# A change to a kernel

A Trainium2 kernel in raw Bass. Each change is traced through the code before it is run; then its result is given, and at the end why.

## The inputs

From the reference program:

~~~python
D_MODEL = 1024
BATCH = 1
SEQ = 256
DEPTH = 2
N_A = DEPTH // 2
N_B = DEPTH - N_A
D_FF = 2816
LRU_WIDTH = D_MODEL
LRU_BLOCKS = 4
LRU_BW = LRU_WIDTH // LRU_BLOCKS
CONV_W = 4
LRU_C = 8.0
N_HEADS = 16
HEAD_DIM = 64
D_ATTN = N_HEADS * HEAD_DIM
Q_BLOCK = 128
EPS = 1e-6
GRID_W = 64
CTX_LEN = 256
FOUR_GROUPS = 4
FOUR_GC = D_MODEL // 8
FOUR_WIDTH = FOUR_GROUPS * FOUR_GC
NA_HEADS = 8
NA_HEAD_DIM = D_MODEL // 16
NA_WIDTH = NA_HEADS * NA_HEAD_DIM
NA_WIN_ROWS = 8
NA_WIN_COLS = 16
POOL_SIZES = (2, 4, 8, 16)
POOL_GC = D_MODEL // len(POOL_SIZES)
MLP_HIDDEN = 4 * D_MODEL
N_MOD = 6
RMS_EPS = 1e-6
N_EVEN = (DEPTH + 1) // 2
N_ODD = DEPTH // 2
_drawn_inputs = setup_inputs
def setup_inputs(seed=0):
    out = dict(first_inputs(seed))
    for name, value in second_inputs(seed + 1).items():
        if name != "x":
            out[name + "_2"] = value
    return out
def setup_inputs(seed=0):
    import zlib
    import numpy as np
    out = dict(_drawn_inputs(seed))
    spreads = {}
    factors = {'ffn1_norm': 8.0,
     'mix_norm': 4.568,
     'a_b_r': 8.0,
     'a_b_i': 8.0,
     'kv_norm': 5.112,
     'k_norm': 8.0,
     'q_norm': 8.0,
     'ffn2_norm': 8.0,
     'norm1_g_2': 7.466,
     'norm2_g_2': 14.7,
     'q_norm_g_2': 24.853,
     'k_norm_g_2': 8.0,
     'rpb_2': 64.0,
     'pool_scale_2': 28.168}
    for name, (base, spread) in spreads.items():
        noise = np.random.default_rng([zlib.crc32(name.encode()), seed]).standard_normal(out[name].shape)
        drawn = base * np.exp(spread * noise) if base else spread * noise
        out[name] = __import__('jax').numpy.asarray(drawn.astype(out[name].dtype))
    for name, factor in factors.items():
        out[name] = (out[name] * factor).astype(out[name].dtype)
    return out
~~~

## The kernel

This version passes the check below. Parts that the changes do not touch are left out, as marked.

~~~python
from contextlib import ExitStack
import numpy as np
from concourse import bass, mybir
F32 = mybir.dt.float32
F32R = mybir.dt.float32r
ALU = mybir.AluOpType
ACT = mybir.ActivationFunctionType
AX_X = mybir.AxisListType.X
P = 128
D = 1024
T = 256
NC = D // P
FF = 2816
FFS = FF // P
MLP = 4096
MLS = MLP // P // 2
# ... lines 17 to 21 left out
UNIT = 1024
RING = 8
AHEAD = 6
LAG = 2
OPS_AT = 4160
GROUPS = [(0, 0), (0, 1), (0, 4), (0, 5), (0, 2), (0, 3), (0, 6), (0, 7), (0, 8), (0, 9), (0, 10), (0, 11)]
GROUPS += [(1, _n) for _n in range(12)]
HOME = {"ffn0": range(0, 4), "ffn1": range(4, 8), "ffn2": range(8, 13), "ffn3": range(13, 18), "mlp0": range(18, 22),
# ... lines 30 to 54 left out
UNITS = _n
assert UNITS % RING == 0
def unit_at(name, kind, j):
    return AT[name] + ORDER[name].index((kind, j))
# ... lines 59 to 86 left out
CC = {"ident": 0, "ones": 128, "tri": 256, "stick": 384, "colmask": 768}
# ... lines 88 to 94 left out
OPS = {n: i for i, n in enumerate("ffn0 mix0 y ffn1 kv ffn2 mix1 att ffn3 even mixed mlp0 pool mlp1".split())}
ACC = {n: i for i, n in enumerate("ffn0 rec gate wout ffn1 k v ffn2 q wo ffn3 k2 fq2 v2 woe mlp0 pool mlp1".split())}
RD = {n: i for i, n in enumerate("ffn0 rec gate wout ffn1 k v ffn2 wo ffn3 k2 fq2 v2 woe mlp0 pool mlp1".split())}
NORMS = "start ffn0 wout ffn1 ctx ffn2 wo ffn3 woe pool".split()
NRM = {n: i for i, n in enumerate(NORMS)}
NORM_BANK = {n: 0 for n in ("start", "wout", "ctx", "wo", "ffn3", "woe", "pool")}
PE_SUMS = ["ffn3"]
POOL_SUMS = {"ctx": 0}
DVE_SUMS = {n: i for i, n in enumerate(n for n in NORMS if n not in PE_SUMS and n not in POOL_SUMS)}
ROOTS = {n: i for i, n in enumerate(n for n in NORMS if n != "ffn2")}
TS = T + 2
KCOL = 300
POOL_REACH = [1, 2, 4, 8]
CTX_FROM = 10
ATT_PUMP = [AT["wo"] + 4, AT["wo"] + 6] + [AT["ffn3"] + _g for _g in range(6)]
# ... lines 110 to 122 stand in the diff
        self.params_in = sem("params_in")
        self.consts_in = sem("consts_in")
        self.mixer_consts_in = sem("mixer_consts_in")
# ... lines 126 to 133 left out
        self.unit_used = sem("unit_used")
        self.operand_hi = sem("operand_hi")
        self.operand_ready = sem("operand_ready")
        self.acc_ready = sem("acc_ready")
# ... lines 138 to 145 left out
        self.up_ready = sem("up_ready")
        self.up_scaled = sem("up_scaled")
        self.up_copied = sem("up_copied")
# ... lines 149 to 158 stand in the diff
        self.shift_hi = sem("shift_hi")
        self.shift_lo = sem("shift_lo")
        self.hid_f32 = sem("hid_f32")
        self.first_down = sem("first_down")
        self.hid_hi_ready = sem("hid_hi_ready")
        self.hid_ready = sem("hid_ready")
# ... lines 165 to 262 left out
def build(nc, stream, x_in, ctx_in, small, consts, late, poolmat, tab, out):
    with ExitStack() as es:
        def sb(name, cols, dt=F32):
            return es.enter_context(nc.sbuf_tensor(name, [P, cols], dt))
        raw = sb("raw", RING * UNIT)
        w_hi = sb("w_hi", RING * UNIT, F32R)
        w_lo = sb("w_lo", RING * UNIT, F32R)
        x_t = sb("x", NC * T)
        hid_hi_t = sb("hid_hi", 2 * 512, F32R)
        hid_lo_t = sb("hid_lo", 2 * 512, F32R)
        u_t = sb("u", OPS_AT + NC * 2 * T, F32R)
        rstd = sb("rstd", T)
        nrm = sb("nrm", 1024)
        prm = sb("prm", NSMALL)
        cst = sb("cst", NCONST)
        mod_t = sb("mod", 2 * NMOD * NC * 2)
        tiny = sb("tiny", NC * len(TY))
# ... lines 280 to 286 stand in the diff
        u_all = u_t[:, 0:4 * NC * T].rearrange("p (k t) -> p k t", k=NC)
        u_both, u_hi = u_all[:, :, 0:2 * T], u_all[:, :, T:3 * T]
        u_hif = u_t[:, 0:4 * NC * T].bitcast(F32).rearrange("p (k t) -> p k t", k=NC)[:, :, T:3 * T]
        m_ops = u_t[:, 0:OPS_AT].rearrange("p (k t) -> p k t", k=NC)
        m_hi, m_lo = m_ops[:, :, 0:TS], m_ops[:, :, TS + 2:2 * TS + 2]
# ... lines 292 to 300 stand in the diff
        hid_lo = hid_lo_t[:, :].rearrange("p (s t) -> p s t", s=2)
        hid_hif = hid_hi_t[:, :].bitcast(F32).rearrange("p (s t) -> p s t", s=2)
        ff_hi = hid_hi_t[:, :].rearrange("p (s t) -> p s t", s=4)
# ... lines 304 to 307 left out
        whole = [buf5[:, 0:UNIT], buf5[:, UNIT:2 * UNIT]]
# ... lines 309 to 322 left out
        ident, ones, tri = (cst[:, CC[n]:CC[n] + P] for n in ("ident", "ones", "tri"))
# ... lines 324 to 331 left out
        def part(l, n, k=None, c=0):
            if k is None:
                return mod[:, l, NC * n:NC * (n + 1), c]
            return mod[:, l, NC * n + k, c:c + 1]
# ... lines 336 to 339 left out
        def half(b):
            return slice(b * 512, (b + 1) * 512)
        def bank2(b):
            return psum[:, b, :].rearrange("p (k t) -> p k t", k=2)
        def over2(row):
            return row.unsqueeze(1).broadcast_to([P, 2, T])
        def sem(name):
            return es.enter_context(nc.semaphore(name))
        S = Signals(sem)
        raw_landed = [sem(f"raw_landed{n}") for n in range(RING // 2)]
# ... lines 350 to 352 left out
        def _(sp):
            sp.dma_start(prm[:, :], small).then_inc(S.params_in, 16)
            def load(pair, src, i=0):
                slot = pair % (RING // 2)
                sp.dma_start(raw[:, 2 * slot * UNIT:2 * (slot + 1) * UNIT], src).then_inc(raw_landed[slot], 16)
            for pair in range(RING // 2):
# ... lines 359 to 362 left out
                if pair == 1:
                    sp.dma_start(cst[:, 0:CC["tri"]], consts[:, 0:CC["tri"]]).then_inc(S.consts_in, 16)
            with sp.Fori(1, UNITS // RING) as i:
                for slot in range(RING // 2):
                    sp.wait_ge(S.lo_ready, RING * i + 2 * slot + 2 - RING)
# ... lines 368 to 370 left out
        def _(pool):
            gp = nc.gpsimd
            def sum_squares(n):
                m = POOL_SUMS[NORMS[n]]
                for b in range(1, 4):
# ... lines 376 to 379 left out
                    gp.tensor_tensor(a, a, buf[4][:, half(b)], ALU.add).then_inc(S.pool_sum, 1)
# ... lines 381 to 401 left out
            for n, name in enumerate(NORMS):
                if name == "ffn0":
                    sum_groups("ffn0")
# ... lines 405 to 407 left out
                    sum_groups("ffn1")
                if name == "woe":
                    sum_groups("ffn2")
                    sum_groups("ffn3")
                    pool.wait_ge(S.acc_ready, 4 * ACC["ffn3"] + 4)
# ... lines 413 to 419 left out
                    sum_groups("mlp0")
                if name in POOL_SUMS:
                    sum_squares(n)
            sum_groups("mlp1")
        @block.scalar
        def _(act):
            sc = nc.scalar
            nxt = [0]
            def split_hi(c):
# ... lines 429 to 431 left out
                act.wait_ge(raw_landed[slot // 2], 16 * (c // RING + 1))
                before = [n for n in range(c - RING, -1, -RING) if n not in MOD_UNIT and n not in WHOLE]
                if before:
                    act.wait_ge(S.unit_used, SPLIT[before[0]] + 1)
                u = slice(slot * UNIT, (slot + 1) * UNIT)
                sc.activation(w_hi[:, u], raw[:, u], ACT.Copy).then_inc(S.hi_ready, 1)
# ... lines 438 to 451 left out
            def square(n, src, b):
                if b == 0 and n:
                    act.wait_ge(S.ms_psum, n)
                sc.activation(buf[4][:, half(b)], src[:, half(b)], ACT.Square).then_inc(S.sq_ready, 1)
# ... lines 456 to 474 left out
                root(name)
            def normed_operand(n, shift):
                for k in range(NC):
# ... lines 478 to 483 stand in the diff
                    if j >= PLAIN:
                        act.wait_ge(S.up_ready, h0 + j + 1)
                        sc.activation(low_sums, psum[:, UP_BANK[j]:UP_BANK[j] + 2, 0:T], ACT.Copy).then_inc(S.up_copied, 1)
                    act.wait_ge(S.up_scaled, h0 + j + 1)
                    sc.activation(sil, t2[:, 0:T], ACT.Silu).then_inc(S.gated, 1)
                    pump_one(ahead)
                    act.wait_ge(S.hid_f32, h0 + j + 1)
                    sc.activation(ff_hi[:, j % 4, :], h32[:, 0:T], ACT.Copy).then_inc(S.hid_hi_ready, 1)
                for j in range(FFS - 2):
                    hidden(j, unit_at(name, "down", j) if j >= 2 else 0)
                    pump_to(c0 + RING + j if j < 2 else unit_at(name, "down", j))
                    if name == "ffn2" and CTX_FROM <= j < CTX_FROM + NC:
# ... lines 496 to 514 left out
            def sqrelu(name):
                c0, h0, m = AT[name], STEPS[name], int(name == "mlp1")
                assert nxt[0] == c0 + AHEAD + 2
                last = min(end_of(name) + 4, UNITS)
                def pumped(j):
                    return min(unit_at(name, "up", j + 1) + 1 + RING + int(MODS_AT[name][j + 1] > 0), last - 1 - 2 * (j == MLS - 2)) if j + 1 < MLS else last - 1
                def relu(j):
                    act.wait_ge(S.up_scaled, h0 + j + 1)
# ... lines 523 to 527 left out
                def copy_sums(j):
                    act.wait_ge(S.up_ready, h0 + j + 1)
                    bank = 4 + 2 * (j % 2)
                    sc.activation(mlp_sums, psum[:, bank:bank + 2, T:2 * T], ACT.Copy).then_inc(S.up_copied, 1)
                def hi(j):
                    act.wait_ge(S.hid_f32, h0 + j + 1)
                    if j == 2:
                        act.wait_ge(S.first_down, m + 1)
                    sc.activation(hid_hi[:, j % 2, :], h32, ACT.Copy).then_inc(S.hid_hi_ready, 1)
# ... lines 537 to 545 stand in the diff
                pump_to(c0 + RING - 1)
                relu(2)
                hi(1)
                pump_to(c0 + 9)
                hi(2)
                pump_to(pumped(2))
                for j in range(3, MLS):
# ... lines 553 to 562 stand in the diff
                            both_hi(k)
                    if name == "mlp0" and j == 8:
                        sc.activation(ps_hi, part(1, 0).unsqueeze(2).broadcast_to([P, NC, 2]), ACT.Copy)\
                          .then_inc(S.pool_shift_hi, 1)
# ... lines 567 to 590 left out
            act.wait_ge(S.mod_summed, HOME["ffn0"][-1] + 1)
# ... lines 592 to 602 left out
            def r_gate(n):
# ... lines 604 to 606 left out
                for k in (2 * n, 2 * n + 1):
                    sc.activation(r[:, k, :], bank2(n)[:, k % 2, :], ACT.Tanh, bias=ty("brh", k), scale=0.5).then_inc(S.r_read, 1)
            def i_gate(n):
                act.wait_ge(S.i_ready, n + 1)
                for k in (2 * n, 2 * n + 1):
                    sc.activation(ig[:, k, :], bank2(n)[:, k % 2, :], ACT.Tanh, bias=ty("bih", k), scale=0.5).then_inc(S.i_read, 1)
            def r_tanh(n):
                if n == 0:
                    act.wait_ge(S.ms_psum, NRM["ffn0"] + 1)
# ... lines 616 to 622 left out
            def mult_root(b):
                act.wait_ge(S.lru_m2, b + 1)
                sc.activation(buf[4][:, half(b)], buf[4][:, half(b)], ACT.Sqrt).then_inc(S.lru_sqrt, 1)
            def gelu(b):
                act.wait_ge(S.acc_read, 4 * RD["gate"] + b + 1)
                sc.activation(buf[1][:, half(b)], buf[1][:, half(b)], ACT.Gelu_apprx_tanh).then_inc(S.gelu_done, 1)
# ... lines 629 to 778 left out
            for m in range(4):
                act.wait_ge(S.k2_turned, m + 1)
                sc.activation(buf[1][:, half(m)], psum[:, 4 + m, :], ACT.Identity, scale=col("kg2")).then_inc(S.k2_out, 1)
            pump_to(AT["v2"] + 2)
            for tt in range(2):
                act.wait_ge(S.acc_ready, 4 * ACC["fq2"] + tt + 1)
                sc.activation(buf[4][:, half(tt)], psum[:, tt, :], ACT.Copy).then_inc(S.f_out, 1)
# ... lines 786 to 792 left out
            def mixed_hi(g):
# ... lines 794 to 796 left out
                sc.activation(hid_hi[:, g % 2, 0:T], psum[:, 6, 0:T], ACT.Copy).then_inc(S.mixed_hi, 1)
            def four_hi(g):
                act.wait_ge(S.dft3, g + 1)
                sc.activation(u_hi[:, g, 0:T], psum[:, 7, 0:T], ACT.Copy).then_inc(S.operand_hi, 1)
            dft1_out(0)
            pump_to(AT["woe"])
            for b in range(2):
                act.wait_ge(S.acc_read, 4 * RD["fq2"] + 2 * b + 2)
                sc.activation(buf[0][:, half(b)], buf[0][:, half(2 + b)], ACT.Square).then_inc(S.q2_sq, 1)
# ... lines 806 to 821 left out
            for b in range(2):
                sc.activation(buf[0][:, half(2 + b)], psum[:, 4 + b, :], ACT.Identity, scale=col("qg2")).then_inc(S.q2_out, 1)
# ... lines 824 to 829 left out
            def na_turn(i):
# ... lines 831 to 835 left out
                sc.activation(dst, psum[:, 6, :].rearrange("p (k q) -> p k q", k=4), ACT.Copy).then_inc(S.na_tout, 1)
            def na_hi(m):
                act.wait_ge(S.na_o, m + 1)
                sc.activation(u_hi[:, 4 + m, 0:T], bank2(7)[:, m % 2, :], ACT.Copy).then_inc(S.operand_hi, 1)
            na_exp(0)
            na_exp(1)
            for kt in range(2):
                act.wait_ge(S.acc_ready, 4 * ACC["v2"] + kt + 1)
                sc.activation(buf[3][:, half(kt)], psum[:, kt, :], ACT.Copy).then_inc(S.v2_out, 1)
# ... lines 845 to 855 left out
            pump_to(AT["mlp0"] + AHEAD - 1)
            act.wait_ge(S.acc_ready, 4 * ACC["woe"] + 1)
            shift_operand(0)
# ... lines 859 to 866 stand in the diff
            sc.preload_act_table_set("sqrt_and_others")
            act.wait_ge(S.mod_biased, 1)
            pump_to(AT["mlp1"] + 3)
            for b in range(4):
                mlp_hi("mlp0", "H1", b)
                if b == 0:
                    shift_operand(1)
                sc.activation(buf[4][:, half(b)], x_t[:, half(b)], ACT.Square).then_inc(S.tok_sq, 1)
            pump_to(AT["mlp1"] + 4)
            for h in range(2):
                act.wait_ge(S.shift_rows, h + 1)
                sc.activation(buf[1][:, half(h)], psum[:, 2 + h, :], ACT.Copy).then_inc(S.shift_copied, 1)
# ... lines 879 to 889 left out
            for b in range(4):
                act.wait_ge(S.acc_read, 4 * RD["mlp1"] + b + 1)
                act.dma_start(out[:, half(b)], x_t[:, half(b)]).then_inc(S.out_done, 16)
        @block.vector
        def _(dve):
# ... lines 895 to 901 left out
            def split_lo(c):
# ... lines 903 to 906 left out
                if c in WHOLE:
                    dve.wait_ge(raw_landed[c % RING // 2], 16 * (c // RING + 1))
# ... lines 909 to 911 left out
                ve.tensor_tensor(w_lo[:, u], raw[:, u], w_hi[:, u].bitcast(F32), ALU.subtract).then_inc(S.lo_ready, 1)
# ... lines 913 to 921 left out
            def modulate(c, g, q):
                dve.wait_ge(raw_landed[(c % RING) // 2], 16 * (c // RING + 1))
# ... lines 924 to 937 left out
                first = macs[0]
                if ctx:
                    mac_done(accumulate(ctx_acc[n], w[0], 2 * q, 1))
                dve.wait_ge(S.mod_mac, first)
                ins = accumulate(acc, w[1], 2 * q + 1, 0)
                if ctx:
                    mac_done(ins)
                    dve.wait_ge(S.mod_mac, first + 1)
# ... lines 946 to 1062 left out
            def swiglu(name):
                c0, h0 = AT[name], STEPS[name]
                def hidden(j, between=0):
                    dve.wait_ge(S.up_ready, h0 + j + 1)
                    b, both = UP_BANK[j], t2.rearrange("p (k t) -> p k t", k=2)
                    if j < PLAIN:
                        ve.tensor_tensor(both, bank2(b), over2(rstd[:, :]), ALU.mult).then_inc(S.up_scaled, 1)
                    else:
# ... lines 1071 to 1074 left out
                        ve.tensor_tensor(both, both, over2(rstd[:, :]), ALU.mult).then_inc(S.up_scaled, 1)
                    pump_one(between)
                    dve.wait_ge(S.gated, h0 + j + 1)
                    ve.tensor_tensor(h32[:, 0:T], sil, t2[:, T:2 * T], ALU.mult).then_inc(S.hid_f32, 1)
                    pump_one(between)
                    dve.wait_ge(S.hid_hi_ready, h0 + j + 1)
                    ve.tensor_tensor(ff_lo[:, j % 4, :], h32[:, 0:T], ff_hif[:, j % 4, :], ALU.subtract)\
                      .then_inc(S.hid_ready, 1)
# ... lines 1083 to 1091 left out
            def context_operand(k):
# ... lines 1093 to 1096 left out
                if k:
                    dve.wait_ge(S.ctx_hi, k)
                    ve.scalar_tensor_tensor(u_lo(k - 1, T), cx[:, k - 1, :], part(0, 0, k - 1, 1),
                                            u_hif[:, k - 1, T:2 * T], ALU.add, ALU.subtract).then_inc(S.ctx_lo, 1)
            def add_bias(l, at, end, c=0):
                link(ve.tensor_tensor(mod[:, l, at:end, c], mod[:, l, at:end, c],
                                      prm[:, COL["bmod"] + 48 * l + at:COL["bmod"] + 48 * l + end], ALU.add))
            def modulation_in(last):
                dve.wait_ge(S.mod_in, 16 * (last + 1))
            def scale_gain(dst, l, n, gain, c=0):
                link(ve.scalar_tensor_tensor(ty(dst, n=NC), part(l, n, c=c), 1.0, col(gain, n=NC), ALU.add, ALU.mult))
            def sqrelu(name):
                c0, h0, m = AT[name], STEPS[name], int(name == "mlp1")
                gain = "H2" if m else "G2"
                assert nxt[0] == c0 + (AHEAD + 2 if name == "mlp0" else AHEAD)
                last = min(end_of(name) + 4, UNITS)
                def pumped(j):
                    return min(unit_at(name, "up", j + 1) + 1 + RING, last - 1 - 2 * (j == MLS - 2)) if j + 1 < MLS else last - 1
                def scaled(j, dst, shift, bank):
                    dve.wait_ge(S.up_ready, h0 + j + 1)
                    ve.tensor_copy(ty(shift, n=2).unsqueeze(2), psum[:, bank:bank + 2, T:T + 1])
                    ve.tensor_tensor(dst.rearrange("p (k t) -> p k t", k=2), psum[:, bank:bank + 2, 0:T],
                                     over2(rstd[:, :]), ALU.mult).then_inc(S.up_scaled, 1)
                def added(j):
                    bank = 4 + 2 * (j % 2)
                    dve.wait_ge(S.up_copied, 4 * (FFS - PLAIN) + m * (MLS - WIDE) + j - WIDE + 1)
                    ve.tensor_tensor(t2.rearrange("p (k t) -> p k t", k=2), psum[:, bank:bank + 2, 0:T], mlp_sums, ALU.add)\
                      .then_inc(S.up_scaled, 1)
                def squared(j):
                    if j in (1, 2):
                        dve.wait_ge(S.hid_ready, h0 + j)
# ... lines 1128 to 1131 left out
                    else:
                        dve.wait_ge(S.up_scaled, h0 + j + 1)
                        ve.scalar_tensor_tensor(h32, t2, 0.0, t2, ALU.max, ALU.mult).then_inc(S.hid_f32, 1)
                def low(j):
                    dve.wait_ge(S.hid_hi_ready, h0 + j + 1)
                    ve.tensor_tensor(hid_lo[:, j % 2, :], h32, hid_hif[:, j % 2, :], ALU.subtract).then_inc(S.hid_ready, 1)
                v = ck(buf[3])
                def both_full(k):
                    ve.scalar_tensor_tensor(v[:, k, :], x[:, k, :], ty(gain, k), rstd[:, :], ALU.mult, ALU.mult).then_inc(S.both_full, 1)
                def both_lo(k):
# ... lines 1142 to 1150 stand in the diff
                pump_to(c0 + AHEAD)
                low(0)
                scaled(2, third, "s_third", 2)
                pump_to(c0 + RING - 1)
                squared(1)
                pump_to(c0 + RING)
# ... lines 1157 to 1159 left out
                pump_to(c0 + 2 + RING)
                low(2)
                pump_to(pumped(2))
                for j in range(3, MLS):
# ... lines 1164 to 1167 left out
                    if 3 < j < MLS - 2:
                        pump_one(pumped(j))
                    squared(j)
                    if 3 < j < MLS - 2:
                        pump_one(pumped(j))
                    low(j)
                    if 3 < j < 8:
                        for k in (2 * j - 8, 2 * j - 7):
                            both_lo(k)
# ... lines 1177 to 1185 stand in the diff
                        ve.tensor_tensor(ps_lo, part(1, 0).unsqueeze(2).broadcast_to([P, NC, 2]), ps_hif, ALU.subtract).then_inc(S.pool_shift_lo, 1)
            dve.wait_ge(S.params_in, 16)
            link(ve.tensor_scalar(ty("relu", n=NC), col("lam", n=NC), -1.0, 0.0, ALU.mult, ALU.max))
            link(ve.tensor_scalar(ty("q", n=NC), col("lam", n=NC), 0.0, None, ALU.max))
            link(ve.tensor_tensor(ty("negabs", n=NC), ty("relu", n=NC), ty("q", n=NC), ALU.add))
            ve.tensor_scalar(ty("negabs", n=NC), ty("negabs", n=NC), -1.0, None, ALU.mult).then_inc(S.lam_abs, 1)
            ve.tensor_scalar(ty("brh", n=NC), col("br", n=NC), 0.5, None, ALU.mult).then_inc(S.lam_ready, 1)
# ... lines 1193 to 1195 left out
            gain_operand_lo("ffn0", "ffn1_0", 0, 4)
            pump_to(1)
            gain_operand_lo("ffn0", "ffn1_0", 4)
# ... lines 1199 to 1215 left out
            def xc_lo(b):
                dve.wait_ge(S.xc_hi, b + 1)
                ve.tensor_tensor(u_lo(slice(2 * b, 2 * b + 2), T), xc[:, 2 * b:2 * b + 2, :],
                                 u_hif[:, 2 * b:2 * b + 2, T:2 * T], ALU.subtract).then_inc(S.xc_lo, 1)
# ... lines 1220 to 1258 left out
            def y_lo(b):
                dve.wait_ge(S.operand_hi, NC * OPS["y"] + 2 * b + 2)
                ve.tensor_tensor(u_lo(slice(2 * b, 2 * b + 2)), ck(buf[1])[:, 2 * b:2 * b + 2, :],
                                 u_hif[:, 2 * b:2 * b + 2, 0:T], ALU.subtract).then_inc(S.operand_ready, 4 if b == 1 else 2)
# ... lines 1263 to 1521 left out
            for kt in range(2, 4):
                acc_ready("v2", kt)
                ve.tensor_copy(buf[3][:, half(kt)], psum[:, kt, :]).then_inc(S.acc_read, 2)
# ... lines 1525 to 1588 left out
            mlp_operand("mlp1", "H2", 0)
            pool_x(1)
            scale_z(3)
            mlp_operand("mlp1", "H2", 1)
            pool_x(2)
            mlp_operand("mlp1", "H2", 2)
            pool_x(3)
            add_squares("pool", 0)
            add_squares("pool", 1)
            mlp_operand("mlp1", "H2", 3)
            add_squares("pool", 2)
            add_squares("pool", 3)
# ... lines 1601 to 1608 stand in the diff
            te = nc.tensor
            def unit_ready(c, i=0):
                pe.wait_ge(S.lo_ready, RING * i + c + 1)
# ... lines 1612 to 1615 left out
            def norm_sum(name):
# ... lines 1617 to 1628 left out
                if n == 0:
                    pe.wait_ge(S.consts_in, 16)
# ... lines 1631 to 1634 left out
            def product(dst, c, at, hi, lo, first, last, begins=None):
# ... lines 1636 to 1638 left out
                if done:
                    ins.then_inc(S.unit_used, done)
# ... lines 1641 to 1644 left out
            def all_k(c, i, dst, w=T):
                unit_ready(c, i)
                for k in range(NC):
                    hi, lo = (u_hi[:, k, 0:T], u_lo(k)) if w == T else (m_hi[:, k, 0:w], m_lo[:, k, 0:w])
                    ins = product(dst, c, k * P, hi, lo, k == 0, k == NC - 1)
                return ins
            def by_chunk(c, op, dsts, done, w=T, shared=True, between=None):
                unit_ready(c + len(dsts) - 1)
                for k in range(NC):
                    operand(op, k)
                    hi, lo = (u_hi[:, k, 0:T], u_lo(k)) if w == T else (m_hi[:, k, 0:w], m_lo[:, k, 0:w])
                    for s in range(len(dsts)):
                        ins = product(dsts[s], c + s, k * P, hi, lo,
                                      k == 0 and (s % 2 == 0 or not shared), k == NC - 1,
                                      begins=int(k == (NC - 1 if s else 2 if between else 0)))
# ... lines 1660 to 1664 left out
            def one_k(c, i, hi, lo, b0, first, last, free=None):
                unit_ready(c, i)
                for n in range(NC):
                    if free and n % 2 == 0:
                        free(n // 2)
                    ins = product(bank2(b0 + n // 2)[:, n % 2, :], c, n * P, hi, lo, first and n % 2 == 0, last)
                    if last and n % 2:
                        ins.then_inc(S.acc_ready, 1)
                return ins
# ... lines 1674 to 1680 left out
            def diagonal_block(c, n, b0, t0, done, begins=None):
                if n % 2 == 0:
                    unit_ready(c)
                for kk in range(2):
                    for mo in range(2):
                        k = 2 * n + kk
                        ins = product(bank2(b0 + n)[:, mo, :], c, ((n % 2) * 4 + kk * 2 + mo) * P,
                                      u_hi[:, k, t0:t0 + T], u_lo(k, t0), kk == 0 and mo == 0, kk == 1,
                                      begins=None if begins is None else begins * (kk == 0 and mo == 0))
                ins.then_inc(done, 1)
            def up(c, i, j, bank, h0):
                if not isinstance(j, int) or j > 2:
                    pe.wait_ge(S.up_scaled, h0 + j - 1)
                all_k(c, i, bank2(bank)[:, 0, :])
                all_k(c + 1, i, bank2(bank)[:, 1, :]).then_inc(S.up_ready, 1)
            def wide_hi(c, i, bank, both=u_both):
                at = (c % RING) * UNIT
                pe.wait_ge(S.hi_ready, (RING - 2) * i + SPLIT[c])
                for k in range(NC):
                    ins = te.matmul(bank2(bank), w_hi[:, at + k * P:at + (k + 1) * P], both[:, k, :], start=k == 0, stop=False,
                                    skip_group_check=True)
                    if k == 0:
                        first = ins
                return first
            def wide_lo(c, i, bank, at_half=1, hi=u_hi):
                at = (c % RING) * UNIT
                unit_ready(c, i)
                for k in range(NC):
                    ins = te.matmul(bank2(bank)[:, at_half, :], w_lo[:, at + k * P:at + (k + 1) * P], hi[:, k, 0:T], start=False,
                                    stop=k == NC - 1, skip_group_check=True)
                    if k == 0:
                        first = ins
                return first, ins
            def wide_up(c, i, j, bank, h0, a0):
                if not isinstance(j, int) or j > PLAIN + 1:
                    pe.wait_ge(S.up_added, a0 + j - PLAIN - 1)
                else:
                    pe.wait_ge(S.up_scaled, h0 + j - 1)
                wide_hi(c, i, bank).then_inc(S.unit_used, 1)
                wide_hi(c + 1, i, bank + 1)
                wide_lo(c, i, bank)
                first, last = wide_lo(c + 1, i, bank + 1)
# ... lines 1723 to 1728 stand in the diff
                    pe.wait_ge(S.hid_ready, h0 + j + 1)
                    one_k(c, i, ff_hi[:, slot, :], ff_lo[:, slot, :], 0, first, last)
                first = [bank2(UP_BANK[j])[:, n, :] for j in range(2) for n in range(2)]
                if name == "ffn0":
                    by_chunk(c0, name, first[:1], S.up_ready)
                    all_k(c0 + 1, 0, first[1]).then_inc(S.up_ready, 1)
                    up(c0 + 2, 0, 1, UP_BANK[1], h0)
                else:
                    by_chunk(c0, name, first, S.up_ready)
                norm_sum(norm)
                free()
                up(unit_at(name, "up", 2), 0, 2, UP_BANK[2], h0)
                up(unit_at(name, "up", 3), 0, 2, UP_BANK[3], h0)
# ... lines 1742 to 1754 left out
            def sqrelu(name, norm, between=None):
                c0, h0, m = AT[name], STEPS[name], int(name == "mlp1")
                def up_pair(j):
                    c, bank = unit_at(name, "up", j), 4 + 2 * (j % 2) if j != 2 else 2
                    if j > 2:
                        pe.wait_ge(S.up_scaled, h0 + max(j - 1, 3))
                    if j >= WIDE:
                        if j == WIDE:
                            pe.wait_ge(S.both_lo, NC * (m + 1))
                        wide_hi(c, 0, bank, m_both).then_inc(S.unit_used, 1)
                        wide_hi(c + 1, 0, bank + 1, m_both)
                        wide_lo(c, 0, bank, 0, m_both)
                        began, done = wide_lo(c + 1, 0, bank + 1, 0, m_both)
                        began.then_inc(S.unit_used, 1)
                        done.then_inc(S.up_ready, 1)
                        begun[0] = c + 1
# ... lines 1771 to 1818 stand in the diff
                pe.wait_ge(S.shift_lo, 1 if name == "mlp0" else 2)
                by_chunk(c0, name, [psum[:, 4 + n, 0:TS] for n in range(3)], S.up_ready, TS, False, between)
                norm_sum(norm)
                all_k(c0 + 3, 0, psum[:, 7, 0:TS], w=TS).then_inc(S.up_ready, 1)
                up_pair(2)
# ... lines 1824 to 1836 stand in the diff
            def gate_chunk(k, done):
                unit_ready(GATE_UNITS[k])
                for n in range(NC):
                    ins = product(bank2(4 + n // 2)[:, n % 2, :], GATE_UNITS[k], n * P, u_hi[:, k, 0:T], u_lo(k),
                                  k == 0 and n % 2 == 0, k == NC - 1, begins=done * (n == 0))
# ... lines 1842 to 1881 left out
            def token_product(dst, c, at, k, tt, first, last, t0=0):
                w, t = slice((c % RING) * UNIT + at, (c % RING) * UNIT + at + 512), slice(t0 + tt * P, t0 + (tt + 1) * P)
                ins = te.matmul(dst, u_hi[:, k, t], w_hi[:, w], start=first, stop=False)
                if begun[0] != c:
                    ins.then_inc(S.unit_used, 1)
# ... lines 1887 to 1901 left out
            def scale_columns():
                pe.wait_ge(S.kv_scale, 1)
                for m, src in enumerate((rstd[:, 0:P], rstd[:, P:T], ms[:, 0:P], ms[:, P:T])):
                    ins = te.matmul(psum[:, 7, KCOL + 2 * m:KCOL + 2 * m + 2], src, ident[:, 0:2], start=m == 0, stop=True,
                                    skip_group_check=True)
# ... lines 1907 to 1963 left out
            def sums_after(g):
# ... lines 1965 to 1972 left out
                te.matmul(psum[:, 5, 0:T].rearrange("p (h c) -> p h c", h=2), tri, s[:, :, T:STICK], start=True, stop=True,
                          skip_group_check=True).then_inc(S.cum_ready, 1)
# ... lines 1975 to 2211 left out
            def pool_shift(g):
                for kk in range(2):
                    k = 2 * g + kk
                    hi, lo = (u[:, k, 0:1].broadcast_to([P, P]) for u in (ps_hi, ps_lo))
# ... lines 2216 to 2220 left out
            def token_sums():
                pe.wait_ge(S.tok_ssq, 1)
                for qt in range(2):
                    ins = te.matmul(psum[:, 0, 2 * qt:2 * qt + 2], buf[4][:, qt * P:(qt + 1) * P], ones[:, 0:2], start=qt == 0, stop=True,
                                    skip_group_check=True)
                ins.then_inc(S.tok_psum, 1)
            def pool_tokens(g):
# ... lines 2228 to 2231 left out
                for mo in range(2):
                    for qt in range(2):
                        lo, hi = (P - reach, T) if qt else (0, P + reach)
# ... lines 2235 to 2251 left out
def weight_stream(w):
# ... lines 2253 to 2259 left out
    def halves(m):
# ... lines 2261 to 2314 left out
def shape_constants():
# ... lines 2316 to 2335 left out
    for g in range(4):
        w = 2 << g
        lo, hi = np.clip(t - w // 2, 0, T), np.clip(t + w - w // 2, 0, T)
# ... lines 2339 to 2370 left out
~~~

## The check

Each version is built for the chip and then run in the instruction-level simulator with its race detector on. The run must end, and the outputs must be finite and agree with the reference within bounds. A version can fail by a data race, a semaphore race, a deadlock, NaN or inf, wrong values, a read of memory that it has not written, or a refusal by the build. The simulator fills memory that was never written with NaN and refuses most reads of bytes that still belong to an earlier tile.

## Change 1, to the kernel above

~~~diff
--- before.py
+++ after.py
@@ -110,13 +110,15 @@
 ATT_LO = [AT["wo"] + _n for _n in (2, 2, 3, 5, 7, 9, 11, 13)]
 PLAIN = 4
 WIDE = 9
-TOKENS = MLS - 2
+TOKENS = MLS - 1
 UP_BANK = [4, 5, 7, 6] + [4 + 2 * (_j % 2) for _j in range(PLAIN, FFS)]
 NA_PUMP = [AT["woe"] + _n for _n in (4, 5, 6, 7, 8, 9, 9, 10)]
 GATE_UNITS = [AT["gates"] + _n for _n in (0, 1, 2, 4, 8, 9, 10, 11)]
 R_UNITS = [AT["gates"] + _n for _n in (3, 6)]
 I_UNITS = [AT["gates"] + _n for _n in (5, 7)]
 FFN_AT = {f"ffn{_n}": _n for _n in range(4)}
+TURN_ORDER = (0, 2, 1, 3)
+TURN_AT = {"mlp0": 0, "mlp1": 1}
 STEPS = {"ffn0": 0, "ffn1": FFS, "ffn2": 2 * FFS, "ffn3": 3 * FFS, "mlp0": 4 * FFS, "mlp1": 4 * FFS + MLS}
 class Signals:
     def __init__(self, sem):
@@ -149,10 +151,10 @@
         self.both_full = sem("both_full")
         self.both_hi = sem("both_hi")
         self.both_lo = sem("both_lo")
-        self.ident_ready = sem("ident_ready")
         self.tok_sums = sem("tok_sums")
-        self.sums_hi = sem("sums_hi")
-        self.sums_lo = sem("sums_lo")
+        self.sums_copied = sem("sums_copied")
+        self.turned = sem("turned")
+        self.turned_added = sem("turned_added")
         self.up_added = sem("up_added")
         self.gated = sem("gated")
         self.relu_done = sem("relu_done")
@@ -280,7 +282,6 @@
         buf = [sb(f"buf{n}", 2048) for n in range(5)]
         buf5 = sb("buf5", NC * (T + CONV - 1))
         mod_row = sb("mod_row", 512)
-        ident_r = sb("ident_r", P, F32R)
         pool_sh = sb("pool_sh", 4 * NC, F32R)
         psum = es.enter_context(nc.psum_tensor("psum", [P, 8, 512], F32))
         x = x_t[:, :].rearrange("p (k t) -> p k t", k=NC)
@@ -292,9 +293,8 @@
         m_hif = u_t[:, 0:OPS_AT].bitcast(F32).rearrange("p (k t) -> p k t", k=NC)[:, :, 0:TS]
         m_both = u_t[:, OPS_AT:].rearrange("p (k t) -> p k t", k=NC)
         m_bothf = u_t[:, OPS_AT:].bitcast(F32).rearrange("p (k t) -> p k t", k=NC)
-        sums = u_t[:, 0:8 * 512].rearrange("p (k t) -> p k t", k=8)
-        sum_hi, sum_lo = sums[:, 0:4, :], sums[:, 4:8, :]
-        sum_hif = u_t[:, 0:4 * 512].bitcast(F32).rearrange("p (k t) -> p k t", k=4)
+        tok_home = {"ffn0": buf[2][:, :].rearrange("p (k t) -> p k t", k=4), "ffn1": buf[2][:, :].rearrange("p (k t) -> p k t", k=4), "ffn2": buf[3][:, :].rearrange("p (k t) -> p k t", k=4), "ffn3": buf[2][:, :].rearrange("p (k t) -> p k t", k=4),
+                    "mlp0": buf[1][:, :].rearrange("p (k t) -> p k t", k=4), "mlp1": buf[1][:, :].rearrange("p (k t) -> p k t", k=4)}
         ps_hi, ps_lo = (pool_sh[:, 2 * NC * n:2 * NC * (n + 1)].rearrange("p (k t) -> p k t", k=NC) for n in range(2))
         ps_hif = pool_sh[:, 0:2 * NC].bitcast(F32).rearrange("p (k t) -> p k t", k=NC)
         hid_hi = hid_hi_t[:, :].rearrange("p (s t) -> p s t", s=2)
@@ -478,6 +478,10 @@
                     act.wait_ge(S.full_ready, NC * n + k + 1)
                     sc.activation(u_hi[:, k, 0:T], ck(buf[3])[:, k, :], ACT.Identity, bias=shift(k))\
                       .then_inc(S.operand_hi, 1)
+            def copy_tokens(name, i):
+                b = TURN_ORDER[i]
+                act.wait_ge(S.tok_sums, 4 * TURN_AT[name] + i + 1)
+                sc.activation(tok_home[name][:, b, :], psum[:, b, :], ACT.Copy).then_inc(S.sums_copied, 1)
             def swiglu(name):
                 c0, h0 = AT[name], STEPS[name]
                 def hidden(j, ahead=0):
@@ -537,9 +541,6 @@
                 def both_hi(k):
                     act.wait_ge(S.both_full, NC * m + k + 1)
                     sc.activation(m_both[:, k, 0:T], ck(buf[3])[:, k, :], ACT.Identity, bias=part(m, 3, k)).then_inc(S.both_hi, 1)
-                def token_sums_hi(b):
-                    act.wait_ge(S.tok_sums, 4 * m + b + 1)
-                    sc.activation(sum_hi[:, b, :], psum[:, b, :], ACT.Copy).then_inc(S.sums_hi, 1)
                 relu(0)
                 relu(1)
                 hi(0)
@@ -553,10 +554,12 @@
                     (relu if j < WIDE else copy_sums)(j)
                     if j < MLS - 2:
                         pump_one(pumped(j))
+                    if j == MLS - 1:
+                        copy_tokens(name, 0)
                     hi(j)
-                    if j == MLS - 2:
-                        for b in range(4):
-                            token_sums_hi(b)
+                    if j == MLS - 1:
+                        for i in range(1, 4):
+                            copy_tokens(name, i)
                     pump_to(pumped(j))
                     if j < 7:
                         for k in (2 * j - 6, 2 * j - 5):
@@ -859,8 +862,6 @@
             for b in range(4):
                 mlp_operand("woe", "G2", b)
             pump_to(AT["mlp0"] + AHEAD + 1)
-            act.wait_ge(S.consts_in, 16)
-            sc.activation(ident_r[:, :], ident, ACT.Copy).then_inc(S.ident_ready, 1)
             root("woe")
             sqrelu("mlp0")
             pump_to(AT["mlp1"] + 2)
@@ -1142,9 +1143,6 @@
                     dve.wait_ge(S.both_hi, NC * m + k + 1)
                     ve.scalar_tensor_tensor(m_both[:, k, T:2 * T], v[:, k, :], part(m, 3, k), m_bothf[:, k, 0:T], ALU.add, ALU.subtract)\
                       .then_inc(S.both_lo, 1)
-                def token_sums_lo(b):
-                    dve.wait_ge(S.sums_hi, 4 * m + b + 1)
-                    ve.tensor_tensor(sum_lo[:, b, :], psum[:, b, :], sum_hif[:, b, :], ALU.subtract).then_inc(S.sums_lo, 1)
                 scaled(0, t2, "s", 4)
                 scaled(1, t_one, "s_one", 6)
                 squared(0)
@@ -1177,9 +1175,16 @@
                     if j < 7:
                         for k in (2 * j - 6, 2 * j - 5):
                             both_full(k)
-                    if j == MLS - 2:
+                    if j == MLS - 1:
+                        if m:
+                            modulation_in(HOME["mlp1"][-1])
+                            add_bias(1, 40, 48)
                         for b in range(4):
-                            token_sums_lo(b)
+                            dve.wait_ge(S.turned, 4 * TURN_AT[name] + b + 1)
+                            for k in (2 * b, 2 * b + 1):
+                                ins = ve.scalar_tensor_tensor(x[:, k, :], bank2(4 + b)[:, k % 2, :], part(m, 5, k), x[:, k, :],
+                                                              ALU.mult, ALU.add)
+                            ins.then_inc(S.turned_added, 1)
                     pump_to(pumped(j))
                     if name == "mlp0" and j == 9:
                         dve.wait_ge(S.pool_shift_hi, 1)
@@ -1601,8 +1606,6 @@
             pump_to(AT["mlp1"] + 5)
             rms("pool")
             sqrelu("mlp1")
-            modulation_in(HOME["mlp1"][-1])
-            add_bias(1, 40, 48)
             update_x("mlp1", lambda k: part(1, 5, k))
         @block.tensor
         def _(pe):
@@ -1723,6 +1726,26 @@
                 first.then_inc(S.unit_used, 1)
                 last.then_inc(S.up_ready, 1)
                 begun[0] = c + 1
+            def token_products(b, c, hi, lo, first, last, begins):
+                w = slice((c % RING) * UNIT + (b % 2) * 512, (c % RING) * UNIT + (b % 2 + 1) * 512)
+                t = slice((b // 2) * P, (b // 2 + 1) * P)
+                ins = te.matmul(psum[:, b, :], hi[:, t], w_hi[:, w], start=first, stop=False, skip_group_check=True)
+                if begins:
+                    ins.then_inc(S.unit_used, 1)
+                te.matmul(psum[:, b, :], lo[:, t], w_hi[:, w], start=False, stop=False, skip_group_check=True)
+                return te.matmul(psum[:, b, :], hi[:, t], w_lo[:, w], start=False, stop=last, skip_group_check=True)
+            def turn_tokens(name, evacuated, count):
+                for n in range(NC):
+                    if n % 4 == 0:
+                        pe.wait_ge(S.sums_copied, 4 * TURN_AT[name] + 2 + n // 2)
+                        pe.wait_ge(evacuated, count - 1 + n // 4)
+                    for tt in range(2):
+                        ins = te.transpose(psum[:, 4 + n // 2, (n % 2) * T + tt * P:(n % 2) * T + (tt + 1) * P],
+                                           tok_home[name][:, 2 * tt + n // 4, (n % 4) * P:(n % 4 + 1) * P], ident)
+                    if n % 2:
+                        ins.then_inc(S.turned, 1)
+            def turned_read(name):
+                pe.wait_ge(S.turned_added, 4 * TURN_AT[name] + 4)
             def swiglu(name, norm, free=lambda: None):
                 c0, h0, a0 = AT[name], STEPS[name], FFN_AT[name] * (FFS - PLAIN)
                 def down(j, slot, c, i=0, first=False, last=False):
@@ -1771,48 +1794,30 @@
                         return
                     all_k(c, 0, psum[:, bank, 0:TS], w=TS)
                     all_k(c + 1, 0, psum[:, bank + 1, 0:TS], w=TS).then_inc(S.up_ready, 1)
-                def token_products(c, n, par, b, first, last, begins):
-                    tt, w = b // 2, slice((c % RING) * UNIT + (b % 2) * 512, (c % RING) * UNIT + (b % 2 + 1) * 512)
-                    t = slice(n * T + tt * P, n * T + (tt + 1) * P)
-                    ins = te.matmul(psum[:, b, :], hid_hi[:, par, t], w_hi[:, w], start=first, stop=False, skip_group_check=True)
-                    if begins:
-                        ins.then_inc(S.unit_used, 1)
-                    te.matmul(psum[:, b, :], hid_lo[:, par, t], w_hi[:, w], start=False, stop=False, skip_group_check=True)
-                    return te.matmul(psum[:, b, :], hid_hi[:, par, t], w_lo[:, w], start=False, stop=last, skip_group_check=True)
                 def down_tokens(j):
                     c, par = unit_at(name, "down", j), j % 2
                     pe.wait_ge(S.hid_ready, h0 + j + 1)
+                    halves = [(hid_hi[:, par, n * T:(n + 1) * T], hid_lo[:, par, n * T:(n + 1) * T]) for n in range(2)]
                     if j < TOKENS - 1:
                         for n in range(2):
                             unit_ready(c + n)
                             for b in range(4):
                                 if j == 0 and n == 0:
                                     third_read(b)
-                                ins = token_products(c + n, n, par, b, j == 0 and n == 0, False, b == 0)
+                                ins = token_products(b, c + n, *halves[n], j == 0 and n == 0, False, b == 0)
                         if j == 0:
                             ins.then_inc(S.first_down, 1)
                     else:
                         unit_ready(c + 1)
-                        for b in range(4):
-                            token_products(c, 0, par, b, False, False, b == 0)
-                            token_products(c + 1, 1, par, b, False, True, b == 3).then_inc(S.tok_sums, 1)
+                        for b in TURN_ORDER:
+                            token_products(b, c, *halves[0], False, False, b == 0)
+                            token_products(b, c + 1, *halves[1], False, True, b == 3).then_inc(S.tok_sums, 1)
                     begun[0] = c + 1
-                def down(j, first=False, last=False):
-                    c, par = unit_at(name, "down", j), j % 2
-                    pe.wait_ge(S.hid_ready, h0 + j + 1)
+                def down_last():
+                    c, par = unit_at(name, "down", MLS - 1), (MLS - 1) % 2
+                    pe.wait_ge(S.hid_ready, h0 + MLS)
                     for n in range(2):
-                        one_k(c + n, 0, hid_hi[:, par, n * T:(n + 1) * T], hid_lo[:, par, n * T:(n + 1) * T], 0,
-                              first and n == 0, last and n == 1, sums_read if first and n == 0 else None)
-                def sums_read(b):
-                    pe.wait_ge(S.sums_lo, 4 * m + b + 1)
-                def turn_sums():
-                    pe.wait_ge(S.ident_ready, 1)
-                    for half in (sum_hi, sum_lo):
-                        for n in range(NC):
-                            for tt in range(2):
-                                te.matmul(bank2(n // 2)[:, n % 2, tt * P:(tt + 1) * P],
-                                          half[:, 2 * tt + n // 4, (n % 4) * P:(n % 4 + 1) * P], ident_r[:, :], start=False, stop=False,
-                                          skip_group_check=True)
+                        one_k(c + n, 0, hid_hi[:, par, n * T:(n + 1) * T], hid_lo[:, par, n * T:(n + 1) * T], 0, n == 0, n == 1)
                 def third_read(b):
                     if b == 2:
                         pe.wait_ge(S.up_scaled, h0 + 3)
@@ -1824,13 +1829,12 @@
                 pe.wait_ge(S.ms_ready, NRM[norm] + 1)
                 down_tokens(0)
                 down_tokens(1)
-                for j in range(3, MLS - 1):
+                for j in range(3, MLS):
                     up_pair(j)
                     down_tokens(j - 1)
-                up_pair(MLS - 1)
-                down(TOKENS, first=True)
-                turn_sums()
-                down(MLS - 1, last=True)
+                turn_tokens(name, S.up_scaled, h0 + MLS)
+                down_last()
+                turned_read(name)
             swiglu("ffn0", "start")
             project("rec", "mix0", 0, lambda b: read("ffn0", b), hooks={2: lambda: norm_sum("ffn0")})
             pe.wait_ge(S.ms_ready, NRM["ffn0"] + 1)
~~~

### Trace

1. The hunks in order.
 - Constants: `TOKENS` goes from `MLS - 2` = 14 to `MLS - 1` = 15. `TURN_ORDER` and `TURN_AT` are new.
 - Signals: `ident_ready`, `sums_hi` and `sums_lo` go. `sums_copied`, `turned` and `turned_added` come.
 - SBUF: `ident_r` goes (128 float32r columns). `sum_hi`/`sum_lo` views of `u_t` go. `tok_home` views `buf[1]` for both mlps.
 - ACT: `copy_tokens` copies banks 0 to 3 into `buf[1]` at j = 15. The old split at j = 14 and the `ident_r` copy go.
 - DVE: `token_sums_lo` goes. At j = 15 turned banks 4 to 7 are multiplied by part 5 and added to `x`. The mlp1 bias add moves inside `sqrelu`.
 - PE: `token_products` takes explicit operands. `turn_tokens` transposes `buf[1]` into banks 4 to 7. `down_last` fills banks 0 to 3. `turned_read` ends the function.

2. Which hidden steps go where? MLS = 4096/128/2 = 16. PE runs `down_tokens(0)`, `down_tokens(1)`, then j = 3..15 with `down_tokens(j - 1)`, so 2..14. `j < TOKENS - 1` is `j < 14`, so j = 14 takes the else branch with `last` True. `down_last` takes j = 15. All 16 steps are used once.

3. Do the final token products signal the right bank? They run b = 0, 2, 1, 3, with one `tok_sums` each. ACT waits `4 * TURN_AT[name] + i + 1` and reads `TURN_ORDER[i]`: mlp0 waits 1..4 and mlp1 waits 5..8, for banks 0, 2, 1, 3. PE meanwhile writes a different bank from the one just signalled. The Trainium skill (PSUM page) makes a collision a matter of bank × quadrant, so ACT on bank 0 beside PE on bank 2 is clean.

4. Does the new order break `unit_used`? Unit c increments at b == 0, the first in order. Unit c+1 increments at b == 3, after `token_products(3, c, ...)`; PE matmuls complete in order, so c is finished. Two increments for two units, as before. `begun[0] = c + 1` is set before `down_last`, and `product` then counts the next unit through `begun`.

5. Transposes: n = 0..3 reads home blocks `2 * tt + n // 4` = 0 and 2, after `sums_copied` >= base + 2, exactly the first two copies. n = 4..7 reads blocks 1 and 3; at n = 4 the wait is base + 4. Feature n is column `(n % 4) * P` of the token block, output `(n % 2) * T + tt * P` in bank 4 + n // 2: bank 4 holds features 0 and 1. DVE reads `bank2(4 + b)[:, k % 2, :]` for k = 2b, 2b+1. The indices agree.

6. Are banks 4 to 7 free when the transposes write? Up step 14 uses banks 4 and 5, step 15 uses banks 6 and 7. At n = 0 the wait is `up_scaled` >= h0 + 15, which is step 14's addition; at n = 4 it is h0 + 16, step 15's. ACT also reads these banks in `copy_sums`, but DVE `added` waits on `up_copied` before its increment, so both readers are covered.

7. Operand legality: `tok_home`, `ident` and `psum` are all fp32 and each block is 128×128. `ident` is in `cst[:, 0:128]`, loaded under `consts_in`, and PE waits for that in `norm_sum` at n = 0. An fp32 transpose does not have the narrow-element pairing; the second transpose of a bank uses other columns and nothing accumulates there. The DVE addition has one PSUM tensor and one SBUF tensor, within the one-PSUM-input limit.

8. Can `down_last` destroy token sums not yet copied? PE has passed `sums_copied` >= base + 4 at n = 4, so all four banks are read. `one_k` starts each bank with `first and n % 2 == 0` for c and never for c+1, so stale `has_written` bits are cleared once per bank. Four `acc_ready` increments follow from the odd n at the last unit. That count matches one per bank.

9. Is there a cycle at j = 15? ACT order is `copy_sums(15)`, bank 0 copy, `hi(15)`, three copies. Bank 0 needs PE's `down_tokens(14)`, which needs `hid_ready` of step 14 and no later hidden step. DVE's `added(15)` needs only `copy_sums(15)`; `low(15)` needs `hi(15)`. `turn_tokens` needs the copies and `up_scaled`. DVE then gets `turned`. No arrow returns.

10. Does DVE wait for `turned` while still owing PE a weight unit? Since `pump_to(AHEAD + 1)` leaves `nxt` at AHEAD + 2, it is inclusive. If the units end with up15, down14, down15, then in mlp1 `pumped(14)` stops at UNITS - 3, the second unit of down14. Only `down_last` needs units UNITS-2 and UNITS-1, and it stands after `turn_tokens`. No deadlock follows.

11. Does the moved mlp1 bias wait have its data? `modulation_in(HOME["mlp1"][-1])` now waits before the `pump_to(pumped(j))` of j = 15. If a modulation unit were left for that pump, it would hang. `MODS_AT` attaches modulation to up steps. The unit order itself is left out. `sum_groups("mlp1")` on Pool shows no wait on this part. For mlp0 the layer 0 bias add is in left-out lines.

12. Is `buf[1]` free? The visible users before mlp0 are `k2_out` and earlier ones; before mlp1, `shift_copied`. After mlp0 ACT rewrites `buf[1]` only behind `shift_rows`, which PE issues after the transposes. The homes of `t2`, `h32` and `mlp_sums` are left out, so an overlap there can be neither shown nor excluded.

13. Is DVE's own write of `x` ordered before `update_x` reads it? The Trainium skill (VectorE page) says the DRAIN does not make a same-engine read-after-write safe, and this code waits on its own `up_scaled` in `squared`. In mlp1 the chain closes: additions, then `lo_ready` of the last units, then PE `unit_ready` in `down_last`, then `acc_ready`. In mlp0 `pumped(14)` reaches end + 1, so down15 is already split and `acc_ready` carries no such order; `turned_read` stands after `down_last`.

14. Following that for mlp0: on hardware the page reports one intervening DVE op as removing the hazard, and several additions and splits intervene. For the detector an ordering wait is wanted. DVE code between `sqrelu("mlp0")` and `update_x` is left out. ACT's wait on `mod_biased` after its own `sqrelu("mlp0")` suggests linked bias additions there, and an own wait on a later DVE compute instruction would close it. Not decided by printed lines.

15. Later bank reuse: the next PE writes of banks 4 to 7 follow `turned_read`, waiting for `turned_added` >= 4 then 8. DVE increments it once per b, so 4 per mlp. Removed waits on `sums_hi`, `sums_lo` and `ident_ready` go with their producers, and SBUF use shrinks.

16. Weighing: indices, banks, counts and engine rules all close. The riskiest access is the mlp0 addition into `x` followed by `update_x`; mlp1's is closed by `unit_ready(c, i)` in `one_k`, mlp0's depends on unprinted lines. A data race there is the main alternative, with an overlap in `buf[1]` next. No certain fault was found, so a pass is forecast.

Verdict before the run: it passes the check (chance of passing: 69 in 100).

### Result

The version failed with a data race.

~~~text
RaceCondition: Single-core race (core 0)
READ(x) without proper synchronization with prior op WRITE(x) which is DVE instruction #1741, but this READ is only synchronized with DVE instructions through #1740.
Prior Instruction I-6615 : DVE TensorScalarPtr wait:S[turned]>=5 out=[dt.float32@x_set:[[2048, 128], [1, 256]]] in=[dt.float32@psum_set+2048:[[4096, 128], [1, 256]], dt.float32@mod_set+136:[[192, 128], [48, 1]], dt.float32@x_set:[[2048, 128], [1, 256]]] op0=AluOpType.mult reverse0=False op1=AluOpType.add reverse1=False apply_transpose=False is_tensor_scalar_addr=False is_scalar_tensor_tensor=True is_tensor_tensor_scan=False negate_second_output=False 
Current Instruction I-6627 : DVE TensorScalarPtr wait:S[acc_ready]>=69 out=[dt.float32@x_set:[[2048, 128], [1, 256]]] in=[dt.float32@psum_set:[[4096, 128], [1, 256]], dt.float32@mod_set+136:[[192, 128], [48, 1]], dt.float32@x_set:[[2048, 128], [1, 256]]] op0=AluOpType.mult reverse0=False op1=AluOpType.add reverse1=False apply_transpose=False is_tensor_scalar_addr=False is_scalar_tensor_tensor=True is_tensor_tensor_scan=False negate_second_output=False 
~~~

## Trying a fix

The message names two DVE instructions of mlp1. The prior one waits for `turned` >= 5 = 4 * 1 + 0 + 1 and adds bank 4 (offset 2048) into `x[:, 0, :]`. The current one waits for `acc_ready` >= 69 = 4 * 17 + 1 and reads the same columns in `update_x("mlp1", ...)`. Its ordering reaches only #1740, just before the addition. Step 13 suspected this pair but called mlp1 closed through later splits; likely no counted `lo_ready` increment follows the additions. `turned_read` stands after `down_last`, so `acc_ready` does not carry `turned_added` either. The change's early additions set this off. A repair must make DVE wait for its own additions. Placing the wait after their loop serves both mlps, with mlp0 no longer resting on unprinted lines.

~~~diff
--- before.py
+++ after.py
@@ -1186,4 +1186,5 @@
                                                               ALU.mult, ALU.add)
                             ins.then_inc(S.turned_added, 1)
+                        dve.wait_ge(S.turned_added, 4 * TURN_AT[name] + 4)
                     pump_to(pumped(j))
                     if name == "mlp0" and j == 9:
~~~

Each pass increments `turned_added` four times, so DVE waits for 4 and then 8, after the last addition into `x`. All eight chunks are then written before `update_x` reads any. The increments come from DVE instructions already issued, so no cycle arises, and mlp1's increments are ordered after mlp0's wait. The remaining risk is a fault behind the first message, such as wrong values; little of the kernel is left after that read. Chance of passing: 90 in 100.

The patched version passed the check.

The run confirms that the wait orders the additions before `update_x`. It does not show where the last weight splits stood, which the try guessed from left-out lines, nor whether mlp0 needed the wait; the patched version was not run on a chip. The patch cures the fault. A wait directly before `update_x("mlp1", ...)` would serve mlp1 alone.

## Why change 1 failed

The deciding rule is the race detector's: a Vector instruction that reads what an earlier one wrote needs a wait or an explicit drain that covers the write. Before the change `sqrelu` made no addition to `x`, so nothing there needed protecting.

Chip harm is unclear. The VectorE page asks for a semaphore, yet one intervening DVE op removed the measured staleness, and seven further additions lie between. Not run.

The trace in hindsight. Step 13 went wrong: "In mlp1 the chain closes: additions, then `lo_ready` of the last units, then PE `unit_ready` in `down_last`, then `acc_ready`." It used as fact what step 10 had put as "If the units end with up15, down14, down15". The message refutes the chain. A later split that PE awaited would have covered the additions, so likely the units that `down_last` needs were split before them.

The printed code showed that no direct wait existed: DVE has none on `turned_added`, and `turned_read(name)` follows the `acc_ready` increments. Step 14 saw the hazard for mlp0 only, then let a guess about other waits weigh towards a pass. Step 16 repeated that mlp1 was closed.

Step 15 counted `turned_added` correctly but asked only about bank reuse. The possible `buf[1]` overlap of step 12 raises nothing in the patched version.

To carry over. When a change makes the Vector engine write data that a later Vector instruction reads, find the wait that covers the write before that read. Do not accept an indirect chain through weight-split semaphores unless the order of the units is established.
